# A change to a kernel

A Trainium2 kernel in raw Bass for eight cores. Each change is traced through the code before it is run; then its result is given, and at the end why.

## The inputs

From the reference program:

~~~python
D_MODEL = 1024
BATCH = 16
SEQ = 256
DEPTH = 4
DEC_BATCH = 4
DEC_SEQ = 1024
PAST_LEN = 256
GRID_W = 64
N_MIXERS = 2
N_DIFF_LAYERS = (DEPTH + 1) // 2
N_NA_LAYERS = DEPTH // 2
DIFF_DK = 64
DIFF_DV = 2 * DIFF_DK
DIFF_HEADS = D_MODEL // (2 * DIFF_DK)
NA_DH = 64
NA_HEADS = D_MODEL // NA_DH
NA_KH_MAX = 8
NA_KW = 16
NA_QB_W = 16
NA_KB_W = NA_QB_W + NA_KW
D_FF = 4 * D_MODEL
ROPE_BASE = 10000.0
EPS = 1e-6
NEG_INF = -1e30
def setup_inputs(seed: int = 0) -> dict:
    key = jax.random.key(seed)
    ks = jax.random.split(key, 40)
    def nrm(k, shape, scale=1.0):
        return jax.random.normal(k, shape, jnp.float32) * scale
    D = D_MODEL
    return {
        "x_prompt": nrm(ks[0], (BATCH, SEQ, D)),
        "x_sample": nrm(ks[1], (DEC_BATCH, DEC_SEQ, D)),
        "cache_diff_k": nrm(ks[2], (DEC_BATCH, N_DIFF_LAYERS, PAST_LEN, DIFF_HEADS, 2 * DIFF_DK)),
        "cache_diff_v": nrm(ks[3], (DEC_BATCH, N_DIFF_LAYERS, PAST_LEN, DIFF_HEADS, DIFF_DV)),
        "cache_na_k": nrm(ks[4], (DEC_BATCH, N_NA_LAYERS, PAST_LEN, NA_HEADS, NA_DH)),
        "cache_na_v": nrm(ks[5], (DEC_BATCH, N_NA_LAYERS, PAST_LEN, NA_HEADS, NA_DH)),
        "c": nrm(ks[6], (DEC_BATCH, D)),
        "c_ctx": nrm(ks[7], (D,)),
        "w_ada": nrm(ks[8], (DEPTH, D, 6 * D), 0.5 * D ** -0.5),
        "b_ada": nrm(ks[9], (DEPTH, 6 * D), 0.01),
        "norm_mix_g": 1.0 + nrm(ks[10], (DEPTH, D), 0.02),
        "norm_mlp_g": 1.0 + nrm(ks[11], (DEPTH, D), 0.02),
        "w_fc1": nrm(ks[12], (DEPTH, D, D_FF), D ** -0.5),
        "w_fc2": nrm(ks[13], (DEPTH, D_FF, D), D_FF ** -0.5),
        "w_qkv_diff": nrm(ks[14], (N_DIFF_LAYERS, D, 3 * D), D ** -0.5),
        "w_o_diff": nrm(ks[15], (N_DIFF_LAYERS, DIFF_HEADS * DIFF_DV, D), (DIFF_HEADS * DIFF_DV) ** -0.5),
        "q_norm_diff_g": 1.0 + nrm(ks[16], (N_DIFF_LAYERS, DIFF_DK), 0.02),
        "k_norm_diff_g": 1.0 + nrm(ks[17], (N_DIFF_LAYERS, DIFF_DK), 0.02),
        "lambda_q1": nrm(ks[18], (N_DIFF_LAYERS, DIFF_DK), 0.1),
        "lambda_k1": nrm(ks[19], (N_DIFF_LAYERS, DIFF_DK), 0.1),
        "lambda_q2": nrm(ks[20], (N_DIFF_LAYERS, DIFF_DK), 0.1),
        "lambda_k2": nrm(ks[21], (N_DIFF_LAYERS, DIFF_DK), 0.1),
        "subln_g": 1.0 + nrm(ks[22], (N_DIFF_LAYERS, DIFF_DV), 0.02),
        "w_qkv_na": nrm(ks[23], (N_NA_LAYERS, D, 3 * D), D ** -0.5),
        "w_o_na": nrm(ks[24], (N_NA_LAYERS, NA_HEADS * NA_DH, D), (NA_HEADS * NA_DH) ** -0.5),
        "q_norm_na_g": 1.0 + nrm(ks[25], (N_NA_LAYERS, NA_DH), 0.02),
        "k_norm_na_g": 1.0 + nrm(ks[26], (N_NA_LAYERS, NA_DH), 0.02),
        "rel_bias_na": nrm(ks[27], (N_NA_LAYERS, NA_HEADS, 2 * NA_KH_MAX - 1, 2 * NA_KW - 1), 0.1),
    }
~~~

## The kernel

This version passes the check below. Parts that the changes do not touch are left out, as marked.

~~~python
import math
from contextlib import ExitStack
import numpy as np
import concourse.bass as bass
import concourse.mybir as mybir
from concourse.bass_utils import run_bass_kernel_spmd
F32 = mybir.dt.float32
BF16 = mybir.dt.bfloat16
AF = mybir.ActivationFunctionType
ALU = mybir.AluOpType
AX = mybir.AxisListType
D = 1024
NT = 1024
DEPTH = 4
L_CTX = 256
# ... lines 16 to 19 left out
def is_na(l):
    return l % 2 == 1
def spread(groups, extra):
    out = []
# ... lines 24 to 46 stand in the diff
                    items.append(("qn",) + back[-2])
                    if is_na(l):
                        items.append(("qf",) + back[-2])
                    elif len(back) >= 3:
                        items.append(("qf",) + back[-3])
                groups.append(items)
                if here and (n >= 1 or len(here) > 3):
# ... lines 54 to 64 stand in the diff
    out = [("ds", l) + tiles[0], ("ds", l) + tiles[1]]
    ahead = 2
    for n, (u, kb) in enumerate(tiles):
        while ahead < min(len(tiles), n + (4 if kb == 0 else 3)):
            out.append(("ds", l) + tiles[ahead])
            ahead += 1
        out.append(("dv", l, u, kb))
        if u > 0 and kb in (2, 4, 8):
            out.append(("de", l, u - 1, {2: 1, 4: 2, 8: 3}[kb]))
        if kb in (2, 4):
            out.append(("adh" if kb == 2 else "ada",) + ada[u])
        if kb == 9:
            out.append(("de", l, u, 0))
    return out, [[("de", l, 15, 1)], [("de", l, 15, 2)], [("de", l, 15, 3)]]
def na_order(l):
    stream = []
    for u in range(16):
        stream += [("ns", l, u, k) for k in (0, 2, 1, 3)]
        if u > 0:
# ... lines 84 to 94 stand in the diff
                    out.append(("bt", l, it[2] + 4))
# ... lines 96 to 121 stand in the diff
        out += [("bt", l + 1, u) for u in range(2)]
    elif l + 1 < DEPTH:
        out.append(("tab", l + 1))
    for g, (m, hf) in enumerate(F2_ORDER):
        for q in range(4):
# ... lines 127 to 133 stand in the diff
                    out += [("nap", l + 1, 0, c, 0) for c in range(8)]
            if l + 1 == DEPTH and q == 3:
# ... lines 136 to 144 stand in the diff
        out += att + o_order(l, late) + mlp_order(l)
    return with_loads(out)
def slab_key(it):
    kind = it[0]
    if kind in ("adh", "ada"):
        return ("ada", it[1], it[2])
# ... lines 151 to 163 left out
    for n, it in enumerate(order):
# ... lines 165 to 171 left out
    for n, it in enumerate(order):
# ... lines 173 to 185 left out
def build_program():
    nc = bass.Bass("TRN2", target_bir_lowering=False)
    order = whole_order()
    seen, nth, at = {}, {}, {}
    for n, it in enumerate(order):
        nth[it] = seen.get(it[0], 0)
        seen[it[0]] = nth[it] + 1
        at[it] = n
    last_use = {}
    for it in order:
        if it[0] != "ld" and slab_key(it) is not None:
            last_use[slab_key(it)] = it
    slab_buf, slab_load, slab_before, in_buf = {}, {}, {}, []
    for n, it in enumerate(order):
# ... lines 200 to 216 left out
        for it in order:
# ... lines 218 to 221 left out
    def count(kind, it):
        return sum(1 for k in order[:at[it]] if k[0] == kind)
    kth = {}
    for it in order:
# ... lines 226 to 228 left out
        return 16 * l + F2_ORDER.index((m, hf))
    def diff_nth(it):
# ... lines 231 to 243 stand in the diff
    w_qk_d = din("w_qk", (DEPTH, 4, 128, 4096))
    w_v_d = din("w_v", (DEPTH, 2, 128, 4096))
# ... lines 246 to 262 stand in the diff
    y_d = dout("y", (128, 8, NT))
    nk_d = dout("nk", (DEPTH, 8, 128, NT))
    nv_d = dout("nv", (DEPTH, NT, D))
    es = ExitStack()
    with es:
        def sb(name, shape, dt):
            return es.enter_context(nc.sbuf_tensor(name, list(shape), dt))
        def sem(name):
            return es.enter_context(nc.semaphore(name))
        xT = sb("xT_sb", (128, 8, NT), F32)
# ... lines 273 to 275 left out
        work = sb("work", (128, 33280), BF16)
# ... lines 277 to 288 left out
        ckT = sb("ckT_sb", (128, 8, L_CTX), BF16)
        tabs = sb("tabs", (128, 4096), F32)
        tab = [tabs[:, i * NT:(i + 1) * NT] for i in range(4)]
# ... lines 292 to 305 left out
        rsn_osb = sb("rsn_osb", (128, 1040), F32)
        rsn = [rsn_osb[:, 0:512], rsn_osb[:, 512:1024]]
        osb = rsn_osb.rearrange("p (a n) -> p a n", a=8)
# ... lines 309 to 328 stand in the diff
        bonesb = sb("bonesb_sb", (128, 128), BF16)
        rropeb = sb("rropeb_sb", (128, 128), BF16)
# ... lines 331 to 337 stand in the diff
        n_sq, n_mm, n_ln, n_rs, n_tw, n_h = [sem(k) for k in ("n_sq", "n_mm", "n_ln", "n_rs", "n_tw", "n_h")]
        att_ld, ones_ok, tab_ld, tab_ok = sem("att_ld"), sem("ones_ok"), sem("tab_ld"), sem("tab_ok")
        lam_p, lam_mm, lam_e = sem("lam_p"), sem("lam_mm"), sem("lam_e")
        q_mm, q_sq, q_cp, q_bo, q_ro, q_ln, q_rs = [
            sem(k) for k in ("q_mm", "q_sq", "q_cp", "q_bo", "q_ro", "q_ln", "q_rs")]
        q_t1, q_t2, q_t3, q_fin, k_bf, k_st = (sem("q_t1"), sem("q_t2"), sem("q_t3"), sem("q_fin"), sem("k_bf"),
                                               [sem("k_st0"), sem("k_st1")])
        v_mm, v_act, v_bf, v_st = sem("v_mm"), sem("v_act"), sem("v_bf"), [sem("v_st0"), sem("v_st1")]
        vex_ld, bt_ld = sem("vex_ld"), [sem("bt_ld%d" % i) for i in range(4)]
        sd_mm, ex_d, av_d, ed_c, ed_u, ed_s, ed_t, ed_q, ed_ss, ed_ln, ed_rs, ed_on, ed_tr, ot_d = [
            sem(k) for k in ("sd_mm", "ex_d", "av_d", "ed_c", "ed_u", "ed_s", "ed_t", "ed_q", "ed_ss", "ed_ln", "ed_rs",
                             "ed_on", "ed_tr", "ot_d")]
        sn_mm, add_n, ex_n, av_n, en_rz, en_on, en_tr, ot_n = [
            sem(k) for k in ("sn_mm", "add_n", "ex_n", "av_n", "en_rz", "en_on", "en_tr", "ot_n")]
        o_mm, o_dve = sem("o_mm"), sem("o_dve")
        f1_mm, f1_relu, f1_sq, f2_mm, f2_dve = [sem(k) for k in ("f1_mm", "f1_relu", "f1_sq", "f2_mm", "f2_dve")]
        y_st = sem("y_st")
        def half(hf):
            return slice(hf * 512, (hf + 1) * 512)
# ... lines 357 to 359 left out
            return ps[:, (4 + a // 3) * 512 + (a % 3) * 130:(4 + a // 3) * 512 + (a % 3) * 130 + 129]
        def accs_d(b):
# ... lines 362 to 367 stand in the diff
        def ring_bank(it):
            n = ring_a[it] - a_layer[it[1]]
            return (0, 1, 2, 3, 6, 7)[n % 6] if is_na(it[1]) else n % 4
# ... lines 371 to 386 stand in the diff
                    if n >= 1:
# ... lines 388 to 393 stand in the diff
                        e.wait_ge(q_t1, 32 * (l // 2 + 1))
                        e.wait_ge(q_t2, 32 * (l // 2 + 1))
# ... lines 396 to 407 left out
                elif kind == "qf" and it[2] == 1:
                    l, X, c, hf = it[1:]
                    kk = kth[it[1:]]
                    e.wait_ge(q_fin, n + 1)
                    e.dma_start(out=nk_d[l, c][:, half(hf)], in_=kst[kk % 2]).then_inc(k_st[kk % 2], 16)
                elif kind == "vex":
# ... lines 414 to 416 left out
                    for h in range(2):
                        src = 0 if h == 0 else 96
# ... lines 419 to 421 left out
                elif kind == "y":
                    m, hf = it[1:]
                    e.wait_ge(f2_dve, f2_n(DEPTH - 1, m, hf) + 1)
                    e.dma_start(out=y_d[:, m, half(hf)], in_=xT[:, m, half(hf)]).then_inc(y_st, 16)
# ... lines 426 to 431 left out
        def pool_program(e):
            def slab_free(key):
# ... lines 434 to 436 left out
                if it[0] == "ada":
                    e.wait_ge(ada_mm, nth[it] + 1)
                elif it[0] == "qk":
                    e.wait_ge(q_mm, nth[it] + 1)
                elif it[0] == "v":
                    e.wait_ge(v_mm, nth[it] + 1)
                elif it[0] == "o":
                    e.wait_ge(o_mm, nth[it] + 1)
                elif it[0] == "f1":
                    e.wait_ge(f1_mm, nth[it] + 1)
                else:
                    e.wait_ge(f2_mm, f2_n(it[1], it[2], 1) + 1)
            src_of = {"ada": w_ada_d, "qk": w_qk_d, "v": w_v_d, "o": w_o_d, "f1": w_fc1_d, "f2": w_fc2_d}
            for it in order:
                kind, n = it[0], nth[it]
                if kind == "ld":
# ... lines 453 to 461 stand in the diff
                elif kind == "ones":
                    l = it[1]
                    if l >= 1:
# ... lines 465 to 470 stand in the diff
                            e.dma_start(out=Vsn[:, b, :, 0:64], in_=cv_d[l, b].rearrange("p (h e) -> p h e", h=16)) \
                                .then_inc(att_ld, 16)
# ... lines 473 to 486 left out
                elif kind == "v":
                    l, s, t = it[1:]
                    e.wait_ge(v_act, n + 1)
                    if is_na(l):
                        src = vst[n % 2].rearrange("p (h e) -> p h e", h=8)
# ... lines 492 to 495 left out
                    else:
                        src = vst[n % 2].rearrange("p (h e) -> p h e", h=4)
# ... lines 498 to 500 left out
                elif kind == "qf" and it[2] == 1:
                    l, X, c, hf = it[1:]
                    src = kst[kth[it[1:]] % 2]
                    ins = e.tensor_copy(out=kT[:, c, half(hf)], in_=src)._wait_ge(q_fin, n + 1)
                    if is_na(l):
                        src = src.rearrange("p (g s n) -> p g s n", g=4, s=4)[:, :, 0 if hf == 1 else 3]
# ... lines 507 to 515 left out
        def pe_program(e):
            def ring_last(l, b):
                it = [k for k in ring_a_items if k[1] == l and ring_bank(k) == b][-1]
                if it[0] == "v":
                    e.wait_ge(v_act, nth[it] + 1)
                elif is_na(l):
                    e.wait_ge(q_fin, nth[("qf",) + it[1:]] + 1)
                else:
                    e.wait_ge(q_t1, diff_nth(it) + 1)
            def ring_free(it):
# ... lines 526 to 532 left out
                if is_na(l) and n < 6:
                    e.wait_ge(ada_ok, ada_before[it])
                    return
                old = ring_a_items[a - (6 if is_na(l) else 4)]
                if old[0] == "v":
                    e.wait_ge(v_act, nth[old] + 1)
                elif is_na(l):
# ... lines 540 to 548 stand in the diff
                key = slab_key(it) if kind != "ld" else None
                if key is not None:
                    e.wait_ge(slab_ld[slab_buf[key]], 16 * slab_load[key])
                if kind in ("adh", "ada"):
                    if kind == "adh":
                        if n == 0:
                            e.wait_ge(scb_ok, 1)
# ... lines 556 to 560 left out
                    for m in (0, 1) if kind == "adh" else (2, 3):
                        for kc in range(8):
                            ins = e.matmul(ps[:, 3584 + m:3585 + m],
                                           slab(it)[:, kc * 512 + m * 128:kc * 512 + (m + 1) * 128],
                                           scb[:, kc:kc + 1], start=kc == 0, stop=kc == 7)
                    if kind == "ada":
# ... lines 567 to 572 stand in the diff
                        else:
                            e.wait_ge(ed_c, 48 * (l // 2 + 1))
                    e.matmul(bank(4 + hf), onesb[:], nsq_slot(it), start=c == 0, stop=c == 7) \
                        ._wait_ge(n_sq, n + 1).then_inc(n_mm, 1)
                elif kind == "qk":
                    l, X, c, hf = it[1:]
                    ring_free(it)
                    col = (c % 2) * 128 + X * 256
                    for kc in range(8):
                        if X == 1 and c == 0:
                            e.wait_ge(n_h, nth["nap", l, 0, kc, hf] + 1)
                        ins = e.matmul(bank(ring_bank(it)), slab(it)[:, kc * 512 + col:kc * 512 + col + 128],
                                       h3[:, kc, half(hf)], start=kc == 0, stop=kc == 7)
                    ins.then_inc(q_mm, 1)
                elif kind == "v":
# ... lines 588 to 590 left out
                        ins = e.matmul(bank(ring_bank(it)), h3[:, kc, t * 128:(t + 1) * 128],
                                       slab(it)[:, kc * 512:(kc + 1) * 512], start=kc == 0, stop=kc == 7)
# ... lines 593 to 598 stand in the diff
                        ._wait_ge(q_sq, n + 1).then_inc(q_bo, 1)
                    if not is_na(l):
# ... lines 601 to 607 left out
                elif kind == "ds":
# ... lines 609 to 614 left out
                    if kb == 0:
                        e.wait_ge(q_fin, nth["qf", l, 0, c, hq] + 1)
# ... lines 617 to 626 left out
                elif kind == "dv":
# ... lines 628 to 630 left out
                    if n % 160 in (0, 80):
                        e.wait_ge(v_bf, 16 * l + 8 + n % 160 // 10)
                        e.wait_ge(ones_ok, l + 1)
                        e.wait_ge(q_ln, 32 * (l + 1))
# ... lines 635 to 657 left out
                elif kind == "ns":
                    l, u, k = it[1:]
                    c, h = u // 2, u % 2
                    R = stream_na[it]
# ... lines 662 to 666 left out
                    if R == 2:
                        e.wait_ge(q_ln, 32 * (l + 1))
                    if k == 0:
                        e.wait_ge(q_fin, nth["qf", l, 0, c, h] + 1)
                    if k == 2 and h == 0:
                        e.wait_ge(k_bf, max(kth[l, 1, c, 0], kth[l, 1, c, 1]) + 1)
                    if R >= 3:
                        old = na_slot[l, R - 3]
                        if old[0] == "ns" and old[3] < 2:
                            e.wait_ge(ex_n, nth[old] + 1)
                        elif old[0] == "ns":
                            e.wait_ge(add_n, 48 * (l // 2) + 3 * old[2] + old[3] - 1)
                        else:
                            e.wait_ge(ot_n, nth[old] + 1)
# ... lines 681 to 733 left out
                elif kind == "nt":
                    l, u = it[1:]
                    U = 16 * (l // 2) + u
                    R = stream_na[it]
                    if R >= 3:
                        old = na_slot[l, R - 3]
                        if old[3] < 2:
                            e.wait_ge(ex_n, nth[old] + 1)
# ... lines 742 to 749 left out
                elif kind == "o":
# ... lines 751 to 760 left out
                    for kc in range(8):
                        if m == 0:
                            e.wait_ge(ot_n if is_na(l) else ot_d, 16 * (l // 2) + 2 * kc + hf + 1)
# ... lines 764 to 766 left out
                elif kind == "f1":
# ... lines 768 to 772 left out
                    for kc in range(8):
                        if f == 0:
                            e.wait_ge(n_h, nth["nap", l, 1, kc, hf] + 1)
# ... lines 776 to 778 left out
                elif kind == "f2":
# ... lines 780 to 786 left out
                    for kc in range(8 * q, 8 * q + 8):
                        if m == 0:
                            e.wait_ge(f1_sq, nth["f1", l, kc, hf] + 1)
                        ins = e.matmul(bank(g % 4), slab(it)[:, kc * 128:(kc + 1) * 128], h1T[:, kc, half(hf)],
                                       start=kc == 0, stop=kc == 31)
                    if q == 3:
# ... lines 793 to 804 stand in the diff
                        if c == 0 and hf == 0 and not is_na(l):
                            e.wait_ge(ed_ss, 16 * (l // 2 + 1))
                    elif l == 0:
# ... lines 808 to 816 stand in the diff
                        ._wait_ge(n_mm, nth["nsq", l, w, 7, hf] + 1).then_inc(n_ln, 1)
                    e.activation(out=rsn[hf], in_=rsn[hf], func=AF.Exp, scale=-0.5) \
                        ._wait_ge(n_ln, n + 1).then_inc(n_rs, 1)
                elif kind == "nap":
                    l, w, c, hf = it[1:]
                    if c == 0 and hf == 0:
                        e.wait_ge(modv_ok, nth["modd", l, w] + 1)
                    e.activation(out=h3[:, c, half(hf)], in_=tw[n % 2][:], func=AF.Identity,
                                 bias=modT[:, l, w * 24 + c:w * 24 + c + 1],
                                 scale=modv[:, l, w * 8 + c:w * 8 + c + 1])._wait_ge(n_tw, n + 1).then_inc(n_h, 1)
                elif kind == "qk":
                    l, X, c, hf = it[1:]
# ... lines 829 to 831 left out
                    e.activation(out=sqb[n % 2], in_=b, func=AF.Square)._wait_ge(q_mm, n + 1).then_inc(q_sq, 1)
# ... lines 833 to 837 left out
                elif kind == "qn":
                    if n >= 2:
                        e.wait_ge(q_fin, n - 1)
                    e.activation(out=rs[n % 2][:], in_=bank(4 + n % 2), func=AF.Ln, bias=EPS, scale=1.0 / 64) \
                        ._wait_ge(q_bo, n + 1).then_inc(q_ln, 1)
                    e.activation(out=rs[n % 2][:], in_=rs[n % 2][:], func=AF.Exp, scale=-0.5) \
                        ._wait_ge(q_ln, n + 1).then_inc(q_rs, 1)
# ... lines 845 to 870 left out
                elif kind == "ns":
                    l, u, k = it[1:]
                    R = stream_na[it]
# ... lines 874 to 886 left out
                elif kind == "nt" and it[2] % 2 == 1:
                    l, u = it[1:]
                    U = 16 * (l // 2) + u
                    e.activation(out=qO[:, u // 2, half(u % 2)], in_=bank(2 * (stream_na[it] % 3)), func=AF.Copy) \
                        ._wait_ge(en_tr, U + 1).then_inc(ot_n, 1)
                elif kind == "f1":
                    if n >= 4:
                        e.wait_ge(f1_sq, n - 3)
                    e.activation(out=relu[n % 4][:], in_=bank(n % 4), func=AF.Relu) \
# ... lines 896 to 902 stand in the diff
                                    in1=lamv[:, 4 * i + 2 * j + 1:4 * i + 2 * j + 2], op=ALU.mult).then_inc(lam_p, 1)
            e.tensor_scalar(qg8[:], qkg[:, 8:10], 0.125, None, op0=ALU.mult).then_inc(small_ok, 1)
            for i in range(2):
                lam_init = 0.8 - 0.6 * math.exp(-0.3 * 2 * i)
                e.scalar_tensor_tensor(out=neglam[:, i:i + 1], in0=lame[:, 2 * i + 1:2 * i + 2], scalar=-lam_init,
                                       in1=lame[:, 2 * i:2 * i + 1], op0=ALU.add, op1=ALU.subtract) \
                    ._wait_ge(lam_e, 1).then_inc(small_ok, 1)
                e.tensor_scalar(subg2[:, i:i + 1], subg[:, i:i + 1], 1.0 - lam_init, None, op0=ALU.mult) \
                    .then_inc(small_ok, 1)
            e.wait_ge(small_ok, 5)
            for it in order:
# ... lines 914 to 926 left out
                elif kind == "nap":
# ... lines 928 to 930 left out
                    e.tensor_tensor(out=tw[n % 2][:], in0=xT[:, c, half(hf)], in1=rsn[hf], op=ALU.mult) \
                        ._wait_ge(n_rs, nth["nrs", l, w, hf] + 1).then_inc(n_tw, 1)
# ... lines 933 to 940 left out
                elif kind == "qk" and not is_na(it[1]):
                    l, X, c, hf = it[1:]
# ... lines 943 to 949 left out
                elif kind == "qn" and not is_na(it[1]):
                    l, X, c, hf = it[1:]
# ... lines 952 to 959 left out
                elif kind == "qf":
                    l, X, c, hf = it[1:]
                    if X == 1:
# ... lines 963 to 966 left out
                        dst = kst[kk % 2]
                    else:
                        dst = qO[:, c, half(hf)]
# ... lines 970 to 1022 left out
                elif kind == "ns" and it[3] >= 2:
                    l, u, k = it[1:]
                    R = stream_na[it]
# ... lines 1026 to 1064 left out
                elif kind == "f1":
                    l, f, hf = it[1:]
                    e.tensor_tensor(out=h1T[:, f, half(hf)], in0=relu[n % 4][:], in1=relu[n % 4][:], op=ALU.mult) \
                        ._wait_ge(f1_relu, n + 1).then_inc(f1_sq, 1)
                elif kind == "f2" and it[4] == 3:
                    l, m, hf, q = it[1:]
                    g = f2_n(l, m, hf)
                    e.scalar_tensor_tensor(out=xT[:, m, half(hf)], in0=bank(g % 4), scalar=modT[:, l, 40 + m:41 + m],
                                           in1=xT[:, m, half(hf)], op0=ALU.mult, op1=ALU.add) \
                        ._wait_ge(f2_mm, g + 1).then_inc(f2_dve, 1)
# ... lines 1075 to 1084 stand in the diff
        if (m % 32) < 16:
            rr[m + 16, m] = -1.0
            swap[m] = m + 16
# ... lines 1088 to 1094 stand in the diff
    return ((4 * g + r) * 64 + 32 * half + 8 * b + e).reshape(-1)
def _rope_tables(tokens):
    n_freq = 16
    freqs = (np.float32(10000.0) ** (-np.arange(n_freq, dtype=np.float32) / np.float32(n_freq))).astype(np.float32)
    ang_row = (tokens // 64).astype(np.float32)[None, :] * freqs[:, None]
    ang_col = (tokens % 64).astype(np.float32)[None, :] * freqs[:, None]
    ang = np.zeros((128, NT), np.float32)
# ... lines 1102 to 1110 left out
    for half in range(2):
# ... lines 1112 to 1146 left out
def kernel(x_prompt, x_sample, cache_diff_k, cache_diff_v, cache_na_k, cache_na_v, c, c_ctx,
           w_ada, b_ada, norm_mix_g, norm_mlp_g, w_fc1, w_fc2,
           w_qkv_diff, w_o_diff, q_norm_diff_g, k_norm_diff_g,
           lambda_q1, lambda_k1, lambda_q2, lambda_k2, subln_g,
# ... lines 1151 to 1157 stand in the diff
        w = np.asarray(w, np.float32)
        k, m = w.shape[0] // 128, w.shape[1] // n
        return w.reshape(k, 128, n, m).transpose(2, 1, 0, 3).reshape(n, 128, k * m)
    qk_cols = np.concatenate([np.concatenate([np.arange(256 * j, 256 * j + 256), 1024 + np.arange(256 * j, 256 * j + 256)])
                              for j in range(4)])
    w_qkv = [np.asarray((w_qkv_diff, w_qkv_na)[l % 2][l // 2], np.float32) for l in range(DEPTH)]
    w_o = [(w_o_diff, w_o_na)[l % 2][l // 2] for l in range(DEPTH)]
    rep2 = lambda v: np.concatenate([np.asarray(v, np.float32)] * 2)
    qg, kg = [rep2(q_norm_diff_g[i]) for i in range(2)], [rep2(k_norm_diff_g[i]) for i in range(2)]
# ... lines 1167 to 1174 stand in the diff
        "w_qk": f(np.stack([slabs_of(w_qkv[l][:, qk_cols], 4) for l in range(DEPTH)])),
        "w_v": f(np.stack([slabs_of(w_qkv[l][:, 2048:], 2) for l in range(DEPTH)])),
# ... lines 1177 to 1191 stand in the diff
        return f(x.T.reshape(8, 128, NT).transpose(1, 0, 2))
    in_maps = []
    for core in range(N_CORES):
        m = dict(shared)
# ... lines 1196 to 1202 stand in the diff
                   for l in range(DEPTH)]
            m["ckT"] = f(np.stack([k.transpose(2, 1, 0) for k in cks]))
            m["cv"] = f(np.stack(cvs))
        else:
# ... lines 1207 to 1213 stand in the diff
    nc = _NC_CACHE["nc"]
    res = run_bass_kernel_spmd(nc, in_maps, core_ids=list(range(N_CORES)))
    R = res.results
    def tokens_of(y):
        return y.transpose(2, 1, 0).reshape(NT, D)
    ys = np.zeros((4, NT, D), np.float32)
# ... lines 1220 to 1226 left out
    nv = [R[4 + g]["nv"] for g in range(4)]
    return (yp, ys, gather([k[0::2] for k in nk], 8), gather([v[0::2] for v in nv], 8),
            gather([k[1::2] for k in nk], 16), gather([v[1::2] for v in nv], 16))
~~~

## The check

Each version is built for the chip and then run in the instruction-level simulator with its race detector on. The run must end, and the outputs must be finite and agree with the reference within bounds. A version can fail by a data race, a semaphore race, a deadlock, NaN or inf, wrong values, a read of memory that it has not written, or a refusal by the build. The simulator fills memory that was never written with NaN and refuses most reads of bytes that still belong to an earlier tile. The race detector takes semaphore waits and drains, with what follows from them, as order. Queue order serves between TensorE's matmuls and transposes, except in the row-tile case below; on another engine it does not order a compute instruction's write after an earlier compute instruction's read, whatever the distance. It also counts as data races, when nothing orders them, two engines on one PSUM bank and 32-partition quadrant, reads included; two matmuls from different row tiles of one tiling mode into one bank and quadrant; and two Pool instructions in which different Q7 cores both read or both write the same 16 partitions, the cores being counted from each operand's start partition. A wait on an engine's compute instruction covers its earlier compute instructions. Most reads of SBUF or PSUM bytes last written under another tensor's name are refused, padding included.

## Change 1, to the kernel above

~~~diff
--- before.py
+++ after.py
@@ -24,23 +24,25 @@
     for i, g in enumerate(groups):
         out += g + extra.get(i, [])
     return out
+def sq(l, w, c, hf):
+    return [("nsa", l, w, c, hf), ("nsq", l, w, c, hf)]
 def late_norm(l, w, start):
-    got = {start: [("nsq", l, w, 7, 1), ("nrs", l, w, 1)]}
+    got = {start: sq(l, w, 7, 1) + [("nrs", l, w, 1)]}
     for i in range(4):
         got[start + 1 + i] = [("nap", l, w, 2 * i, 1), ("nap", l, w, 2 * i + 1, 1)]
     return got
 def proj_order(l):
     groups, back = [], []
     vs = [("v", l, s, t) for s in range(2) for t in range(8)]
-    nv = [3, 3, 3, 3, 2, 2, 0, 0] if is_na(l) else [2, 2, 2, 2, 2, 2, 0, 4]
-    for j in range(4):
-        blocks = [[(X, i, hf) for X in (1, 0) for i in range(2)] for hf in range(2)]
-        if j == 3:
-            blocks = [[(X, i, hf) for hf in range(2) for i in range(2)] for X in (1, 0)]
-        for b, block in enumerate(blocks):
-            here = [vs.pop(0) for _ in range(nv[2 * j + b])]
-            for n, (X, i, hf) in enumerate(block):
-                g = (l, X, 2 * j + i, hf)
+    nv = [3, 3, 3, 3, 2, 2, 0, 0] if is_na(l) else [2, 2, 2, 2, 2, 2, 0, 4] if l else [2, 2, 0, 2, 2, 4, 0, 4]
+    blocks = [[(X, 2 * j + i, hf) for X in (1, 0) for i in range(2)] for j in range(3) for hf in range(2)]
+    blocks += [[(X, 6 + i, hf) for hf in range(2) for i in range(2)] for X in (1, 0)]
+    if l == 0:
+        blocks = blocks[0:6:2] + blocks[1:6:2] + blocks[6:]
+    for b, block in enumerate(blocks):
+            here = [vs.pop(0) for _ in range(nv[b])]
+            for n, (X, c, hf) in enumerate(block):
+                g = (l, X, c, hf)
                 items = [("qk",) + g]
                 back.append(g)
                 if len(back) >= 2:
@@ -54,11 +56,17 @@
                     groups.append([here.pop(0)])
     tail = [("qn",) + back[-1]]
     tail += [("qf",) + back[-1]] if is_na(l) else [("qf",) + back[-2], ("qf",) + back[-1]]
-    extra = late_norm(l, 0, 0) if l > 0 else {0: [("nrs", l, 0, 1)], **{
-        1 + i: [("nap", l, 0, 2 * i, 1), ("nap", l, 0, 2 * i + 1, 1)] for i in range(4)}}
-    if is_na(l):
-        extra[43] = [("vex", l)]
-    return [("ones", l)] + spread(groups, extra) + tail
+    if l > 0:
+        extra = late_norm(l, 0, 0)
+        if is_na(l):
+            extra[45] = [("vex", l)]
+        return [("ones", l)] + spread(groups, extra) + tail
+    extra = {7 + i: [("nsa", l, 0, 2 * i, 1), ("nsa", l, 0, 2 * i + 1, 1)] for i in range(4)}
+    extra[11] = [("nsq", l, 0, c, 1) for c in range(8)] + [("nrs", l, 0, 1)]
+    for i in range(4):
+        extra[12 + i] = [("nap", l, 0, 2 * i, 1), ("nap", l, 0, 2 * i + 1, 1)]
+    extra[16] = [("ones", l)]
+    return spread(groups, extra) + tail
 def diff_order(l):
     ada = [(l, s) for s in range(4, 12)] + [(l + 1, s) for s in range(8)]
     tiles = [(u, kb) for u in range(16) for kb in range(10)]
@@ -84,11 +92,16 @@
             stream.append(("nt", l, u - 1))
         stream.append(("ns", l, u, 4))
     out = stream[:3]
+    held = []
     for n, it in enumerate(stream):
         if n + 3 < len(stream):
             out.append(stream[n + 3])
         if it[0] == "ns":
-            out.append(("nv",) + it[1:])
+            if it[3] == 0 and it[2] > 0:
+                held.append(("nv",) + it[1:])
+                continue
+            out += held + [("nv",) + it[1:]]
+            held = []
             if it[3] == 4:
                 out.append(("ne", l, it[2]))
                 if it[2] + 4 < 16:
@@ -96,26 +109,27 @@
     return [("bt", l, 2), ("bt", l, 3)] + out, [[("nt", l, 15)]]
 def o_order(l, late):
     groups = [[("o", l, m, hf)] for hf in range(2) for m in range(8)]
-    extra = {}
+    extra = {i: [] for i in range(16)}
     for i, items in enumerate(late):
-        extra[i] = list(items)
-    for n in range(13):
-        extra[n + 3] = extra.get(n + 3, []) + [("nsq", l, 1, n % 8, n // 8)]
+        extra[i] += items
+    for n in range(16):
+        extra[min(n + 1, 15)].append(("nsa", l, 1, n % 8, n // 8))
+        if n < 14:
+            extra[min(n + 3, 15)].append(("nsq", l, 1, n % 8, n // 8))
     extra[10].append(("nrs", l, 1, 0))
-    for i in range(4):
-        extra[11 + i] += [("nap", l, 1, 2 * i, 0), ("nap", l, 1, 2 * i + 1, 0)]
+    for c in range(8):
+        extra[(11, 11, 12, 12, 13, 14, 14, 15)[c]].append(("nap", l, 1, c, 0))
     return [("modd", l, 1)] + spread(groups, extra)
 F2_ORDER = [(m, hf) for m in range(6) for hf in range(2)] + [(6, 0), (7, 0), (6, 1), (7, 1)]
 def mlp_order(l):
-    pairs = [(s, hf) for s in (0, 1) for hf in (0,)] + [(s, 1) for s in (0, 1)]
-    pairs += [(s, hf) for s in range(2, 8) for hf in range(2)]
+    pairs = [(s, hf) for hf in range(2) for s in range(3)] + [(s, hf) for s in range(3, 8) for hf in range(2)]
     groups = [[("f1", l, 4 * s + m4, hf)] for s, hf in pairs for m4 in range(4)]
-    extra = {0: [("nsq", l, 1, 5, 1)], 1: [("nsq", l, 1, 6, 1)], 2: [("nsq", l, 1, 7, 1), ("nrs", l, 1, 1)]}
-    for i in range(4):
-        extra[3 + i] = [("nap", l, 1, 2 * i, 1), ("nap", l, 1, 2 * i + 1, 1)]
+    extra = {0: [("nsq", l, 1, 6, 1)], 1: [("nsq", l, 1, 7, 1), ("nrs", l, 1, 1)]}
+    for c in range(8):
+        extra[3 + c] = [("nap", l, 1, c, 1)]
     ada = {0: [(1, s) for s in range(8, 12)], 1: [(2, s) for s in range(4)], 2: [(3, s) for s in range(8, 12)]}.get(l, [])
     for i, it in enumerate(ada):
-        extra[20 + 10 * i] = [("adh",) + it, ("ada",) + it]
+        extra[26 + 8 * i] = [("adh",) + it, ("ada",) + it]
     out = spread(groups, extra)
     late_modd = [("modd", l + 1, 0)] if l + 1 < DEPTH else []
     if l + 1 < DEPTH and is_na(l + 1):
@@ -127,7 +141,7 @@
             out.append(("f2", l, m, hf, q))
             if l + 1 < DEPTH and q == 1 and g > 0:
                 pm, phf = F2_ORDER[g - 1]
-                out.append(("nsq", l + 1, 0, pm, phf))
+                out += sq(l + 1, 0, pm, phf)
                 if (pm, phf) == (7, 0):
                     out += late_modd
                     out.append(("nrs", l + 1, 0, 0))
@@ -136,9 +150,14 @@
                 out.append(("y", m, hf))
     return out
 def whole_order():
-    out = [(k, 0, s) for s in range(4) for k in ("adh", "ada")]
-    out += [("nsq", 0, 0, c, hf) for hf in range(2) for c in range(8)]
-    out += [("modd", 0, 0), ("nrs", 0, 0, 0)] + [("nap", 0, 0, c, 0) for c in range(8)] + [("tab", 0)]
+    out = [("tab", 0)]
+    for s in range(4):
+        if s == 2:
+            for c in range(8):
+                out += sq(0, 0, c, 0)
+            out.append(("nrs", 0, 0, 0))
+        out += [("adh", 0, s), ("ada", 0, s)]
+    out += [("modd", 0, 0)] + [("nap", 0, 0, c, 0) for c in range(8)]
     for l in range(DEPTH):
         out += proj_order(l)
         att, late = na_order(l) if is_na(l) else diff_order(l)
@@ -231,13 +250,13 @@
         return nth[it] - 32 * (it[1] // 2)
     ada_before = {it: count("ada", it) for it in order if it[0] in ("modd", "qk", "qn", "v", "de")}
     ot_before = {it: sum(1 for k in order[:at[it]] if k[0] == "de" and k[3] == 3) for it in order if it[0] == "adh"}
-    CONST_SP, CONST_POOL = 16 * 8, 16 * 5
+    CONST_POOL = 16 * 3
     def din(name, shape):
         return nc.dram_tensor(name, list(shape), F32, kind="ExternalInput").ap()
     def dout(name, shape):
         return nc.dram_tensor(name, list(shape), F32, kind="ExternalOutput").ap()
     x_d = din("xT", (128, 8, NT))
-    cond_d = din("condT", (128, 8))
+    cst_d = din("cst", (128, 287))
     ck_d = din("ckT", (DEPTH, 128, 8, L_CTX))
     cv_d = din("cv", (DEPTH, 2, 128, D))
     w_ada_d = din("w_ada", (DEPTH, 12, 128, 4096))
@@ -246,17 +265,9 @@
     w_o_d = din("w_o", (DEPTH, 2, 128, 4096))
     w_fc1_d = din("w_fc1", (DEPTH, 8, 128, 4096))
     w_fc2_d = din("w_fc2", (DEPTH, 8, 128, 4096))
-    b_ada_d = din("b_adaT", (128, DEPTH * 48))
-    gnorm_d = din("gnormT", (128, DEPTH * 16))
-    qkg_d = din("qkg", (128, 12))
-    subg_d = din("subg", (128, 2))
-    lamv_d = din("lamv", (64, 8))
     ident_d = din("ident", (128, 128))
-    ones_d = din("ones", (128, 128))
-    bones_d = din("blockones", (128, 128))
     rrope_d = din("rropeT", (128, 128))
     flag_d = din("flag", (128, 96))
-    flag1_d = din("flag1", (128, 1))
     cos_d = din("cosT", (128, NT))
     sin_d = din("sinT", (128, NT))
     bias_d = din("bias", (2, 16, 128, 2048))
@@ -309,20 +320,16 @@
         sbias = [b.rearrange("p (h n) -> p h n", h=2) for b in (rsn_osb[:, 0:1024], vst2[:, :])]
         modT = sb("modT", (128, DEPTH, 48), F32)
         modv = sb("modv", (128, DEPTH, 16), F32)
-        badaT = sb("badaT", (128, DEPTH * 48), F32)
-        gnorm = sb("gnorm", (128, DEPTH * 16), F32)
-        condT = sb("condT_sb", (128, 8), F32)
+        cst = sb("cst_sb", (128, 287), F32)
+        condT, badaT, gnorm = cst[:, 0:8], cst[:, 8:200], cst[:, 200:264]
+        qkg, subg, lamv, flag = cst[:, 264:276], cst[:, 276:278], cst[0:64, 278:286], cst[:, 286:287]
         scb = sb("scb", (128, 8), BF16)
-        qkg = sb("qkg_sb", (128, 12), F32)
         qg8 = sb("qg8", (128, 2), F32)
-        subg = sb("subg_sb", (128, 2), F32)
         subg2 = sb("subg2_sb", (128, 2), F32)
-        lamv = sb("lamv_sb", (64, 8), F32)
         lamp = sb("lamp_sb", (64, 4), F32)
         lame = sb("lame_sb", (128, 4), F32)
         neglam = sb("neglam_sb", (128, 2), F32)
         onesf = sb("onesf_sb", (64, 128), F32)
-        flag = sb("flag_sb", (128, 1), F32)
         flagb = sb("flagb_sb", (128, 96), BF16)
         identb = sb("identb_sb", (128, 128), BF16)
         onesb = sb("onesb_sb", (128, 128), BF16)
@@ -331,7 +338,7 @@
         erz = [sb("erz%d" % i, (128, 8), F32) for i in range(2)]
         ess = [sb("ess%d" % i, (128, 8), F32) for i in range(2)]
         ps = es.enter_context(nc.psum_tensor("ps", [128, 4096], F32))
-        const_sp, const_pool, scb_ok, small_ok = sem("const_sp"), sem("const_pool"), sem("scb_ok"), sem("small_ok")
+        const_sp, const_pool, ones_set, scb_ok, small_ok = sem("const_sp"), sem("const_pool"), sem("ones_set"), sem("scb_ok"), sem("small_ok")
         x_ld = [sem("x_ld0"), sem("x_ld1")]
         slab_ld = [sem("slab_ld%d" % i) for i in range(NS)]
         ada_mm, ada_ok, modv_ok = sem("ada_mm"), sem("ada_ok"), sem("modv_ok")
@@ -362,6 +369,9 @@
             na = (3, 3, 2)[b]
             return ps[:, (4 + b) * 512:(4 + b) * 512 + na * 130].rearrange("p (a n) -> p a n", n=130)[:, :, 0:129]
         def nsq_slot(it):
+            l, w, c, hf = it[1:]
+            if (l, w, hf) == (0, 0, 1):
+                return work[:, 16640 + 512 * c:17152 + 512 * c] if c < 4 else ckT[:, 2 * c - 8:2 * c - 6]
             return nsb[nth[it] % 4]
         def slab(it):
             return slabs[slab_buf[slab_key(it)]]
@@ -371,16 +381,8 @@
         block = es.enter_context(nc.Block())
         @block.sync
         def sync_program(e):
-            e.dma_start(out=condT[:], in_=cond_d).then_inc(const_sp, 16)
+            e.dma_start(out=cst[:], in_=cst_d).then_inc(const_sp, 16)
             e.dma_start(out=xT[:, :, half(0)], in_=x_d[:, :, half(0)]).then_inc(x_ld[0], 16)
-            e.dma_start(out=badaT[:], in_=b_ada_d).then_inc(const_sp, 16)
-            e.dma_start(out=gnorm[:], in_=gnorm_d).then_inc(const_sp, 16)
-            e.dma_start(out=qkg[:], in_=qkg_d).then_inc(const_sp, 16)
-            e.dma_start(out=subg[:], in_=subg_d).then_inc(const_sp, 16)
-            e.dma_start(out=lamv[:], in_=lamv_d).then_inc(const_sp, 16)
-            e.dma_start(out=onesf[:], in_=ones_d[0:64, :]).then_inc(const_sp, 16)
-            e.dma_start(out=flag[:], in_=flag1_d).then_inc(const_sp, 16)
-            e.dma_start(out=xT[:, :, half(1)], in_=x_d[:, :, half(1)]).then_inc(x_ld[1], 16)
             for it in order:
                 kind, n = it[0], nth[it]
                 if kind == "tab":
@@ -388,6 +390,9 @@
                         e.wait_ge(add_n, 48)
                     e.dma_start(out=tab[0], in_=cos_d).then_inc(tab_ld, 16)
                     e.dma_start(out=tab[1], in_=sin_d).then_inc(tab_ld, 16)
+                    if n == 0:
+                        e.wait_ge(slab_ld[slab_buf["ada", 0, 2]], 16)
+                        e.dma_start(out=xT[:, :, half(1)], in_=x_d[:, :, half(1)]).then_inc(x_ld[1], 16)
                 elif kind == "bt":
                     l, u = it[1:]
                     if u < 2:
@@ -453,9 +458,7 @@
                     slab_free(it[1:])
                     b = slab_buf[it[1:]]
                     e.dma_start(out=slabs[b][:], in_=src_of[it[1]][it[2], it[3]]).then_inc(slab_ld[b], 16)
-                    if n == 0:
-                        e.dma_start(out=onesb[:], in_=ones_d).then_inc(const_pool, 16)
-                        e.dma_start(out=bonesb[:], in_=bones_d).then_inc(const_pool, 16)
+                    if n == 2:
                         e.dma_start(out=rropeb[:], in_=rrope_d).then_inc(const_pool, 16)
                         e.dma_start(out=identb[:], in_=ident_d).then_inc(const_pool, 16)
                         e.dma_start(out=flagb[:], in_=flag_d).then_inc(const_pool, 16)
@@ -465,6 +468,7 @@
                         e.wait_ge(f2_mm, 16 * l)
                     else:
                         e.wait_ge(const_pool, CONST_POOL)
+                        e.wait_ge(n_mm, 16)
                     e.dma_start(out=ckT[:], in_=ck_d[l]).then_inc(att_ld, 16)
                     if is_na(l):
                         for b in range(2):
@@ -540,9 +544,7 @@
                     e.wait_ge(q_fin, nth[("qf",) + old[1:]] + 1)
                 else:
                     e.wait_ge(q_t1, diff_nth(old) + 1)
-            e.wait_ge(const_sp, CONST_SP)
-            e.wait_ge(const_pool, CONST_POOL)
-            e.wait_ge(lam_p, 4)
+            e.wait_ge(lam_p, 5)
             e.matmul(ps[:, 7 * 512:7 * 512 + 4], onesf[:, :], lamp[:, :], start=True, stop=True).then_inc(lam_mm, 1)
             for it in order:
                 kind, n = it[0], nth[it]
@@ -567,6 +569,10 @@
                         ins.then_inc(ada_mm, 1)
                 elif kind == "nsq":
                     l, w, c, hf = it[1:]
+                    if n == 0:
+                        e.wait_ge(ones_set, 5)
+                    if (l, w, c, hf) == (0, 0, 0, 1):
+                        e.wait_ge(q_ln, count("qn", it))
                     if w == 1 and c == 0 and hf == 0:
                         if is_na(l):
                             e.wait_ge(ot_n, 16 * (l // 2 + 1))
@@ -593,6 +599,10 @@
                     ins.then_inc(v_mm, 1)
                 elif kind == "qn":
                     l, X, c, hf = it[1:]
+                    if n == 0:
+                        e.wait_ge(const_pool, CONST_POOL)
+                    if n % 2 == 1:
+                        e.wait_ge(n_ln, count("nrs", it))
                     if n >= 2:
                         e.wait_ge(q_ln, n - 1)
                     e.matmul(bank(4 + n % 2), bonesb[:], sqb[n % 2], start=True, stop=True) \
@@ -793,12 +803,12 @@
                         ins.then_inc(f2_mm, 1)
         @block.scalar
         def act_program(e):
-            e.wait_ge(const_sp, CONST_SP)
-            e.activation(out=scb[:], in_=condT[:], func=AF.Silu).then_inc(scb_ok, 1)
+            e.wait_ge(const_sp, 16)
+            e.activation(out=scb[:], in_=condT, func=AF.Silu).then_inc(scb_ok, 1)
             e.activation(out=lame[:], in_=ps[:, 7 * 512:7 * 512 + 4], func=AF.Exp)._wait_ge(lam_mm, 1).then_inc(lam_e, 1)
             for it in order:
                 kind, n = it[0], nth[it]
-                if kind == "nsq":
+                if kind == "nsa":
                     l, w, c, hf = it[1:]
                     if w == 1:
                         e.wait_ge(o_dve, nth["o", l, c, hf] + 1)
@@ -808,9 +818,12 @@
                         e.wait_ge(x_ld[hf], 16)
                     else:
                         e.wait_ge(f2_dve, f2_n(l - 1, c, hf) + 1)
-                    if n >= 4:
+                    if n >= 4 and (l, w, hf) != (0, 0, 1):
                         e.wait_ge(n_mm, n - 3)
-                    e.activation(out=nsq_slot(it), in_=xT[:, c, half(hf)], func=AF.Square).then_inc(n_sq, 1)
+                    dst, src = nsq_slot(it), xT[:, c, half(hf)]
+                    if (l, w, hf) == (0, 0, 1) and c >= 4:
+                        src = src.rearrange("p (b n) -> p b n", b=2)
+                    e.activation(out=dst, in_=src, func=AF.Square).then_inc(n_sq, 1)
                 elif kind == "nrs":
                     l, w, hf = it[1:]
                     e.activation(out=rsn[hf], in_=bank(4 + hf), func=AF.Ln, bias=EPS, scale=1.0 / D) \
@@ -896,7 +909,13 @@
                         ._wait_ge(f1_mm, n + 1).then_inc(f1_relu, 1)
         @block.vector
         def dve_program(e):
-            e.wait_ge(const_sp, CONST_SP)
+            e.wait_ge(const_sp, 16)
+            e.memset(onesf[:], 1.0).then_inc(lam_p, 1)
+            e.memset(onesb[:], 1.0).then_inc(ones_set, 1)
+            e.memset(bonesb[0:64, 0:64], 1.0).then_inc(ones_set, 1)
+            e.memset(bonesb[64:128, 64:128], 1.0).then_inc(ones_set, 1)
+            e.memset(bonesb[0:64, 64:128], 0.0).then_inc(ones_set, 1)
+            e.memset(bonesb[64:128, 0:64], 0.0).then_inc(ones_set, 1)
             for i in range(2):
                 for j in range(2):
                     e.tensor_tensor(out=lamp[:, 2 * i + j:2 * i + j + 1], in0=lamv[:, 4 * i + 2 * j:4 * i + 2 * j + 1],
@@ -1075,10 +1094,6 @@
     return nc
 def _const_tables():
     ident = np.eye(128, dtype=np.float32)
-    ones = np.ones((128, 128), np.float32)
-    bones = np.zeros((128, 128), np.float32)
-    bones[:64, :64] = 1.0
-    bones[64:, 64:] = 1.0
     rr = np.zeros((128, 128), np.float32)
     swap = np.zeros(128, np.int64)
     for m in range(128):
@@ -1088,7 +1103,7 @@
         else:
             rr[m - 16, m] = 1.0
             swap[m] = m - 16
-    return ident, ones, bones, rr, swap
+    return ident, rr, swap
 def _token_order():
     half, g, b, r, e = np.meshgrid(np.arange(2), np.arange(4), np.arange(4), np.arange(4), np.arange(8),
                                    indexing="ij")
@@ -1151,7 +1166,7 @@
            w_qkv_na, w_o_na, q_norm_na_g, k_norm_na_g, rel_bias_na):
     f = lambda a: np.ascontiguousarray(np.asarray(a, dtype=np.float32))
     x_prompt, x_sample = f(x_prompt), f(x_sample)
-    ident, ones, bones, rr, swap = _const_tables()
+    ident, rr, swap = _const_tables()
     def col_t(v, ncol):
         return np.asarray(v, np.float32).reshape(ncol, 128).T
     def slabs_of(w, n):
@@ -1167,8 +1182,10 @@
     qkg = np.stack(qg + [g[swap] for g in qg] + kg + [g[swap] for g in kg]
                    + [rep2(q_norm_na_g[i]) for i in range(2)] + [rep2(k_norm_na_g[i]) for i in range(2)], axis=1)
     subg = np.stack([np.asarray(subln_g[i], np.float32) for i in range(2)], axis=1)
-    lamv = np.stack([np.asarray(v[i], np.float32) for i in range(2)
-                     for v in (lambda_q1, lambda_k1, lambda_q2, lambda_k2)], axis=1)
+    lamv = np.zeros((128, 8), np.float32)
+    lamv[:64] = np.stack([np.asarray(v[i], np.float32) for i in range(2)
+                          for v in (lambda_q1, lambda_k1, lambda_q2, lambda_k2)], axis=1)
+    badaT = np.concatenate([col_t(b_ada[l], 48) for l in range(DEPTH)], axis=1)
     gnorm = np.concatenate([col_t(g, 8) for l in range(DEPTH) for g in (norm_mix_g[l], norm_mlp_g[l])], axis=1)
     shared = {
         "w_ada": f(np.stack([slabs_of(w_ada[l], 12) for l in range(DEPTH)])),
@@ -1177,15 +1194,13 @@
         "w_o": f(np.stack([slabs_of(w_o[l], 2) for l in range(DEPTH)])),
         "w_fc1": f(np.stack([slabs_of(w_fc1[l], 8) for l in range(DEPTH)])),
         "w_fc2": f(np.stack([slabs_of(w_fc2[l], 8) for l in range(DEPTH)])),
-        "b_adaT": f(np.concatenate([col_t(b_ada[l], 48) for l in range(DEPTH)], axis=1)),
-        "gnormT": f(gnorm), "qkg": f(qkg), "subg": f(subg), "lamv": f(lamv),
-        "ident": ident, "ones": ones, "blockones": bones, "rropeT": rr,
+        "ident": ident, "rropeT": rr,
     }
     tokens = _token_order()
     cos_s, sin_s = _rope_tables(tokens)
-    latent = {"flag": np.ones((128, 96), np.float32), "flag1": np.ones((128, 1), np.float32), "cosT": cos_s, "sinT": sin_s,
+    latent = {"flag": np.ones((128, 96), np.float32), "cosT": cos_s, "sinT": sin_s,
               "bias": _bias_tables(np.asarray(rel_bias_na, np.float32))}
-    prompt = {"flag": np.zeros((128, 96), np.float32), "flag1": np.zeros((128, 1), np.float32), "cosT": np.ones((128, NT), np.float32),
+    prompt = {"flag": np.zeros((128, 96), np.float32), "cosT": np.ones((128, NT), np.float32),
               "sinT": np.zeros((128, NT), np.float32), "bias": _prompt_bias(),
               "ckT": np.zeros((DEPTH, 128, 8, L_CTX), np.float32), "cv": np.zeros((DEPTH, 2, 128, D), np.float32)}
     def chunks_t(x):
@@ -1196,7 +1211,7 @@
         if core < 4:
             m.update(latent)
             m["xT"] = chunks_t(x_sample[core][tokens])
-            m["condT"] = f(col_t(c[core], 8))
+            cond = c[core]
             cks = [np.asarray((cache_diff_k, cache_na_k)[l % 2][core, l // 2], np.float32).reshape(L_CTX, 8, 128)
                    for l in range(DEPTH)]
             cvs = [np.asarray((cache_diff_v, cache_na_v)[l % 2][core, l // 2], np.float32).reshape(2, 128, D)
@@ -1207,7 +1222,8 @@
             p0 = (core - 4) * 4
             m.update(prompt)
             m["xT"] = chunks_t(x_prompt[p0:p0 + 4].reshape(NT, D))
-            m["condT"] = f(col_t(c_ctx, 8))
+            cond = c_ctx
+        m["cst"] = f(np.concatenate([col_t(cond, 8), badaT, gnorm, qkg, subg, lamv, m["flag"][:, 0:1]], axis=1))
         in_maps.append(m)
     if "nc" not in _NC_CACHE:
         _NC_CACHE["nc"] = build_program()
~~~

### Trace

1. Hunks in order.
 - `sq`, `late_norm`: the square (ACT, `nsa`) and the ones-matmul (PE, `nsq`) become two items.
 - `proj_order`: layer 0 runs half 0 of c 0..5, then half 1, then c 6..7. Its half-1 norm sits at groups 7..15, `ones` after group 16; `vex` moves from 43 to 45.
 - `na_order`: `nv` with k=0 and u>0 is held for one item.
 - `o_order`, `mlp_order`: `nsa` runs ahead of `nsq`, naps are spread, f1 pairs and ada slots change.
 - `whole_order`: `tab` first, norm before ada slab 2.
 - Constants: one `cst` DMA of 287 columns; ones and block-ones by DVE memset; `CONST_POOL` 48; new semaphore `ones_set`.
 - `nsq_slot`: layer 0, half 1 uses `work[:, 16640...]` and `ckT`.
 - Waits: Pool `n_mm` 16; PE `ones_set` 5, `q_ln`, `n_ln`, `const_pool` at the first qn, `lam_p` 5. SP loads x half 1 after ada slab 2.
 - Host: arrays packed into `cst`.

2. Packing. 8+192+64+12+2+8+1 = 287, matching the slices 0:8, 8:200, 200:264, 264:276, 276:278, 278:286, 286:287. `lamv` is padded to 128 rows and read at 0:64. `m["flag"]` is set by `m.update` before use. One DMA adds 16 to `const_sp`; ACT and DVE wait for 16, the full count that the Trainium skill's DMA page requires.

3. Memsets. `onesf` adds 1 to `lam_p` and the four products add 4, so `e.wait_ge(lam_p, 5)` covers both matmul operands. `onesb` and the four `bonesb` quarters make 5 on `ones_set`; the quarters tile 128x128 without overlap. PE waits for 5 at nsq 0, before every qn in its queue. ACT's `lame` needs `lam_mm`, then DVE needs `lam_e`: no cycle.

4. Removed startup waits on PE. Who now orders `rropeb` and `identb` before PE? The three DMAs at `n == 2` total 48, and `if n == 0: e.wait_ge(const_pool, CONST_POOL)` at qn 0 precedes rope and transposes. Pool waits for the same 48 before layer 0's `ones`, so `flagb` is covered there.

5. SP start. `tab` is SP's first item and issues cos and sin, then waits `slab_ld[slab_buf["ada", 0, 2]]` for 16. Pool's third load supplies it. Refilling that buffer needs the PE to have finished with it, and the PE waits for the same 16. x half 0 was issued earlier, so ada work cannot depend on the blocked SP. Closed.

6. Numbering. `nsa` n and `nsq` n must name the same tile, since the PE waits `n_sq` n+1 and both index `nth % 4`.
 - Start: pairs, n = 0..7.
 - Layer 0 half 1: nsa c 0..7 at groups 7..10, nsq c 0..7 at 11, n = 8..15.
 - `o_order`: nsa 0..15 ascending, nsq 0..13 there, then (6,1) and (7,1) at `mlp_order` extras 0 and 1.
 - f2: pairs; (7,1) comes as a pair in `late_norm`.
 Sequences agree everywhere.

7. Slot reuse. An ordinary nsa n waits `n_mm >= n-3`. In `o_order`, local nsa 8 is at extra 9 and needs nsq 4, placed at extra 7. The last, nsa 15 at extra 15, needs nsq 11 at extra 14. No cycle. Global n=16 uses `nsb` slot 0, among the norm items last used by n=4, and waits for 13.

8. Layer 0 groups. Blocks 0 and 1 have four qk and two v each: groups 0..5 and 6..11. Block 2 has no v: 12..15. Group 16 is qk (1,0,1), the first reader of `h3` half 1. Its naps follow groups 12..15, and `if X == 1 and c == 0` waits `n_h` per kc. Values t 4..7 start in block 3. The nv list sums to 16.

9. PSUM bank 5. qn writes `bank(4 + n % 2)`; nsq half 1 writes bank 5 at extra 11. Can it meet ACT's Ln of an odd qn? `e.wait_ge(q_ln, count("qn", it))` orders every earlier Ln first. Does that wait cycle through `q_fin`? ACT's qn k-1 needs qf k-3, which lies one qk group earlier. Afterwards, can an odd qn overwrite bank 5 before the nrs Ln reads it? Its q_sq may predate the nrs, but `if n % 2 == 1: e.wait_ge(n_ln, count("nrs", it))` requires 2 from then on. Bank 4 is only read by nrs(0,0,0), ahead of every q_sq on ACT.

10. The borrowed slots. c 0..3 take `work` columns 16640..18687, and c 4..7 take two 256-column rows of `ckT` each. ACT's source is rearranged to (128,2,256), matching that destination. The matmul's moving operand is (128,2,256) against a 512-column output: equal element counts, 512 contiguous values. Whether the builder wants equal ranks is not shown.
 For `ckT` the only writer afterwards is the `ones` DMA, after `e.wait_ge(n_mm, 16)`, by which time all sixteen reads are done. The `work` layout lines are left out. The 2048 columns fit under two 1040-column V blocks, the cached ones that `ones` fills after the same wait, but that placement is not verifiable from the printed lines. The bytes keep their tensor names.

11. `ones` after early v copies. Pool writes v for layer 0 before `ones` now. `ones` loads cached rows, and the rest of its body is left out; a whole-tile fill would destroy v, while a fill of the ones columns would not. PE's `ones_ok` wait still precedes the first dv, and the 16-count wait sits after all sixteen nsq items in the order, so Pool cannot block them.

12. `na_order`. At ns k=0 the item ns3 is issued; at k=2 nt(u-1) is issued, then nv0, nv2. nt(u-1) needs ne(u-1), emitted after nv(u-1,4), earlier. PE's slot waits concern R-3, already exponentiated by ACT from the stream. ACT waiting for an older `nv` does not stop the PE from reaching it. The `nv` order 0,2,1,3,4 is unchanged, so its counts hold.

13. `o_order` norm. nsa 0 is at extra 1 and waits `o_dve`, and in diff layers `ed_ss` 16*(l//2+1). The stage of de(15) that raises `ed_ss` is left out; stages 1 and 2 precede nsa 0 in the queues and stage 3 follows. The chain of names (`ed_ss`, `ed_ln`, `ed_rs`, `ed_on`, `ed_tr`) makes an early stage likely. If a stage-3 ACT item were needed, this would hang. nrs half 0 follows nsq 7, both at extra 10, and its naps start at 11.

14. `mlp_order`. Half 0 of slabs 0..2 is groups 0..11; half-1 naps follow groups 3..10; half-1 f1 starts at 12. The nrs at extra 1 follows nsq (7,1). Ada extras reach 26+24 = 50 of 64, so none is dropped. Slab buffers now hold three qk or f1 slabs at once; their assignment is generated from the order in left-out lines.

15. Order-dependent counts: `nth`, `kth`, `diff_nth` and `ring_a` are rebuilt from the order, and v order stays s then t, so `v_bf` counts hold. `vex` at 45 still follows the last v (by group 39) and stays inside 48 groups.

16. Weighing. No fault is established. The riskiest new access is the half-1 squares parked in `work` and `ckT`, closed for `ckT` by Pool's `e.wait_ge(n_mm, 16)`; the bank 5 sharing is closed by the `q_ln` and `n_ln` waits. Residual doubt is in left-out lines: the `work` layout, the body of `ones`, and the `ed_ss` stage. The forecast is a pass.

Verdict before the run: it passes the check (chance of passing: 73 in 100).

### Result

The version passed the check. It also gave the right result on a Trainium2 chip.

## Why change 1 passed

A near version failed with a data race:

~~~text
RaceCondition: Serialization hazard (Pool instruction with Q7 core 4 writing SBUF partitions 64-79 then Pool instruction with Q7 core 0 writing SBUF partitions 64-79): the earlier instruction is Pool instruction #6 and engine Pool is only synchronized with Pool instructions through #4 when the current instruction issues; two Q7 cores both reading, or both writing, the same 16 SBUF partitions at the same time can corrupt data and hang the Pool engine (seen on trn2 hardware). Make the Pool engine wait for the earlier instruction's completion before it issues the current one.
Earlier instruction:
[cut]
~~~

From that version to this one (the hunks that bear on the fault; 4 others are left out):

~~~diff
--- before.py
+++ after.py
@@ -458,10 +459,4 @@
                     b = slab_buf[it[1:]]
                     e.dma_start(out=slabs[b][:], in_=src_of[it[1]][it[2], it[3]]).then_inc(slab_ld[b], 16)
-                    if n == 0:
-                        e.memset(onesb[:], 1.0)
-                        e.memset(bonesb[0:64, 0:64], 1.0)
-                        e.memset(bonesb[64:128, 64:128], 1.0)
-                        e.memset(bonesb[0:64, 64:128], 0.0)
-                        e.memset(bonesb[64:128, 0:64], 0.0).then_inc(ones_set, 1)
                     if n == 2:
                         e.dma_start(out=rropeb[:], in_=rrope_d).then_inc(const_pool, 16)
@@ -576,5 +571,7 @@
                     l, w, c, hf = it[1:]
                     if n == 0:
-                        e.wait_ge(ones_set, 1)
+                        e.wait_ge(ones_set, 5)
+                    if (l, w, c, hf) == (0, 0, 0, 1):
+                        e.wait_ge(q_ln, count("qn", it))
                     if w == 1 and c == 0 and hf == 0:
                         if is_na(l):
@@ -605,4 +602,6 @@
                     if n == 0:
                         e.wait_ge(const_pool, CONST_POOL)
+                    if n % 2 == 1:
+                        e.wait_ge(n_ln, count("nrs", it))
                     if n >= 2:
                         e.wait_ge(q_ln, n - 1)
@@ -910,4 +912,9 @@
             e.wait_ge(const_sp, 16)
             e.memset(onesf[:], 1.0).then_inc(lam_p, 1)
+            e.memset(onesb[:], 1.0).then_inc(ones_set, 1)
+            e.memset(bonesb[0:64, 0:64], 1.0).then_inc(ones_set, 1)
+            e.memset(bonesb[64:128, 64:128], 1.0).then_inc(ones_set, 1)
+            e.memset(bonesb[0:64, 64:128], 0.0).then_inc(ones_set, 1)
+            e.memset(bonesb[64:128, 0:64], 0.0).then_inc(ones_set, 1)
             for i in range(2):
                 for j in range(2):
~~~

The place most easily broken is the building of the ones matrices, which replace two DMAs. Here VectorE writes them: `e.memset(onesb[:], 1.0)` and four `bonesb` quarters, each with `.then_inc(ones_set, 1)`, and PE holds its first norm matmul on `e.wait_ge(ones_set, 5)`. The Pool-core rule does not touch VectorE.

The near version issued the same five memsets on Pool, with no wait between them and one increment on the last. The deciding rule comes from the message and the check's statement: two Pool instructions in which different Q7 cores write the same 16 partitions need a wait between them, cores being counted from the operand's start partition. `onesb[:]` starts at 0, so core 4 writes 64-79; `bonesb[64:128, 64:128]` starts at 64, so core 0 writes 64-79. The message's operands are cut, but of the five memsets only `onesb[:]` has core 4 writing 64-79, and `bonesb[64:128, 64:128]` is the first after it that has core 0 writing there; `bonesb[0:64, 0:64]` stops at partition 63. Different tensors do not help, since the rule goes by partitions.

The same diff adds the bank 5 waits, `e.wait_ge(q_ln, count("qn", it))` and `e.wait_ge(n_ln, count("nrs", it))`. No run shown here lacks only these waits.

The trace in hindsight. The forecast was right. Step 3 closed the memsets by counts (5 on `lam_p`, 5 on `ones_set`), which hold, but did not see that the choice of VectorE is what avoids the Pool hazard. Steps 9 and 10 closed the bank 5 and `ckT` risks by the right lines.

Step 9 is false in "Bank 4 is only read by nrs(0,0,0)": the `qn` Ln reads `bank(4 + n % 2)`, bank 4 for even n, and later half-0 `nrs` items read it too. Step 12 is false in "already exponentiated by ACT" as a statement about every R-3 item: the printed waits are on `ex_n` only for an `ns` with k below 2, on `add_n` for k of 2 or more, and on `ot_n` for a transpose.

Steps 10, 11 and 13 rested on left-out lines: the `work` layout, the body of `ones`, the `ed_ss` stage. Step 5's third load and step 14's slab assignment did as well. The pass settles these doubts for the check; the version also ran correctly on the chip.

To carry over. When constant set-up becomes several memsets on Pool with different start partitions, count the Q7 cores from each start and look for a wait between any two that put different cores on the same 16 partitions, even in different tensors.
